# A change to a kernel

A Trainium2 kernel in Tile. Each change is traced through the code before it is run; then its result is given, and at the end why.

## The inputs

From the reference program:

~~~python
D_MODEL = 1024
BATCH = 1
SEQ = 256
DEPTH = 2
D_FF = 2816
NORM_EPS = 1e-6
LRU_WIDTH = 512
LRU_HEADS = 8
LRU_HEAD_DIM = LRU_WIDTH // LRU_HEADS
LRU_CONV_WIDTH = 4
LRU_C = 8.0
MLA_HEADS = 8
QK_NOPE_DIM = 64
QK_ROPE_DIM = 32
V_HEAD_DIM = 64
Q_LORA_RANK = 384
KV_LORA_RANK = 256
ROPE_THETA = 10000.0
Q_BLOCK = 128
CONV_CH = 512
CONV_WIDTH = 31
N_BRANCH = 3
IN_A = 2 * LRU_WIDTH
IN_B = Q_LORA_RANK + KV_LORA_RANK + QK_ROPE_DIM
IN_C = 2 * CONV_CH
IN_G = N_BRANCH * D_MODEL
D_IN = IN_A + IN_B + IN_C + IN_G
MAX_POS_OFFSET = 4096
N_HEADS = 16
HEAD_DIM = 64
ATTN_WIDTH = N_HEADS * HEAD_DIM
DILATED_PATTERNS = ((128, 1), (512, 4), (2048, 16))
N_GROUPS = len(DILATED_PATTERNS)
FOX_Q_BLOCK = 128
ROT_DIM = HEAD_DIM // 4
ROPE_THETA_2 = 500000.0
D_FF_2 = -(-8 * D_MODEL // (3 * 256)) * 256
RMS_EPS = 1e-6
NEG_INF = -1e30
N_MIXERS = 2
N_A_LAYERS = (DEPTH + 1) // 2
N_B_LAYERS = DEPTH // 2
_drawn_inputs = setup_inputs
def setup_inputs(seed=0):
    out = dict(first_inputs(seed))
    for name, value in second_inputs(seed + 1).items():
        if name != "x":
            out[name + "_2"] = value
    return out
def setup_inputs(seed=0):
    import zlib
    import numpy as np
    out = dict(_drawn_inputs(seed))
    spreads = {}
    factors = {'ffn1_norm': 3.658,
     'mix_norm': 2.968,
     'lru_b_gate': 8.0,
     'q_norm': 8.0,
     'kv_norm': 8.0,
     'conv_ln_g': 3.847,
     'conv_ln_b': 3.898,
     'ffn2_norm': 4.258,
     'a_norm_2': 6.989,
     'b_norm_2': 6.551,
     'ffn_norm_2': 2.667,
     'final_norm_2': 2.667}
    for name, (base, spread) in spreads.items():
        noise = np.random.default_rng([zlib.crc32(name.encode()), seed]).standard_normal(out[name].shape)
        drawn = base * np.exp(spread * noise) if base else spread * noise
        out[name] = __import__('jax').numpy.asarray(drawn.astype(out[name].dtype))
    for name, factor in factors.items():
        out[name] = (out[name] * factor).astype(out[name].dtype)
    return out
~~~

## The kernel

This version passes the check below. Parts that the changes do not touch are left out, as marked.

~~~python
import itertools
import math
from contextlib import ExitStack, nullcontext
import numpy as np
import concourse.bass as bass
import concourse.tile as tile
from concourse import mybir
from concourse.masks import make_identity
F32 = mybir.dt.float32
F32R = mybir.dt.float32r
BF16 = mybir.dt.bfloat16
I32 = mybir.dt.int32
AF = mybir.ActivationFunctionType
OP = mybir.AluOpType
AX = mybir.AxisListType
S = 256
# ... lines 17 to 25 left out
HD = 64
NEG = -1e30
EPS = 1e-6
COLS = 1024
# ... lines 30 to 51 left out
        for hf in range(2):
# ... lines 53 to 57 left out
    for hf in range(2):
# ... lines 59 to 61 left out
WSPEC = {
# ... lines 63 to 81 left out
    kt = WSPEC[name][0] // 128
# ... lines 83 to 93 left out
        V = W[l].reshape(K // 128, 128, W.shape[2])
# ... lines 95 to 124 left out
    return np.ascontiguousarray(np.concatenate(parts, axis=1))
# ... lines 126 to 133 left out
def _constants():
    t = np.arange(128)[:, None]
    s = np.arange(128)[None, :]
    masks = np.zeros((128, 4, 3, 128), np.float32)
# ... lines 138 to 149 left out
    tri = (t <= s).astype(f32)
    n = np.arange(256)
    pos = [n, (n % 64) * 4 + n // 64, (n % 16) * 16 + n // 16]
    pos = np.stack([q.reshape(2, 128)[i] for q in pos for i in range(2)], axis=1).astype(f32)
    misc = np.concatenate([np.tile(freq, (128, 1)), pos, tri], axis=1)
    return masks.reshape(128, 4 * 384), np.ascontiguousarray(misc.astype(f32))
FM_AT = 56
TM_AT = {256: 8}
RINGS = {
# ... lines 159 to 166 stand in the diff
        self.pool, self.rest = pool, rest
    def tile(self, shape, dtype, name, **kw):
        n = math.prod(shape[1:])
        size = mybir.dt.size(dtype)
        if self.rest is not None and dtype is not F32R:
            return self.rest.tile(list(shape), dtype, name=name, **kw)
        per = self.LINE // size
        if n % per == 0:
            return self.pool.tile(list(shape), dtype, name=name, **kw)
        flat = self.pool.tile([shape[0], -(-n // per) * per], dtype, name=name, **kw)[:, :n]
        if len(shape) == 2:
            return flat
        names = "abcd"[:len(shape) - 1]
        return flat.rearrange(f"p ({' '.join(names)}) -> p {' '.join(names)}", **dict(zip(names, shape[1:])))
class K:
    def __init__(self, ctx, tc, A):
        self.ctx, self.tc, self.nc, self.A = ctx, tc, tc.nc, A
        self.n = 0
        P = lambda n, b=1, **k: Pool(ctx.enter_context(tc.tile_pool(name=n, bufs=b, **k)))
        self.const = P("const")
        self.const.pool.tile([128, 32], F32, name="lead")
        self.xp = P("xp")
        self.wp = P("wp", 3)
        self.sp = ctx.enter_context(tc.tile_pool(name="sp", bufs=2))
        self.sp.tile([128, 48], F32, name="lead2", bufs=1)
        pp = P("pp", space=bass.MemoryType.PSUM)
# ... lines 193 to 198 stand in the diff
        self.used = dict.fromkeys(self.rings, 0)
    def ring(self, role):
        if role not in self.rings:
            role = "q"
        r = self.rings[role]
        self.used[role] += 1
        return r[(self.used[role] - 1) % len(r)]
    def mm(self):
        return self.bank[:, self.ring("m"), :]
# ... lines 208 to 210 left out
    def pt(self, role="q"):
        return self.bank[:, self.ring(role), :]
# ... lines 213 to 222 left out
    def consts(self):
        nc, A, c = self.nc, self.A, self.const
        self.x = self.xp.tile([128, 2, D], F32, name="x")
        self.ident = c.tile([128, 128], F32, name="ident")
# ... lines 227 to 233 left out
        self.XH = self.xp.tile([128, 8, S], F32R, name="XH")
        self.XL = self.xp.tile([128, 8, S], F32R, name="XL")
        self.half = c.tile([128, 4], F32, name="half")
        for i, v in enumerate((-0.5, 0.5, 0.5, 1.0)):
            nc.vector.memset(self.half[:, i:i + 1], v)
        self.identb = c.tile([128, 128], BF16, name="identb")
        self.masks = c.tile([128, 4, 384], BF16, name="masks")
        self.misc = c.tile([128, 30 + 128], F32, name="misc")
        self.tri = self.misc[:, 30:]
        self.ones = c.tile([128, 128], F32, name="ones")
        self.cos = c.tile([128, 2, 40], F32, name="cos")
        self.sin = c.tile([128, 2, 40], F32, name="sin")
# ... lines 246 to 252 stand in the diff
        nc.vector.tensor_copy(self.identb, self.ident)
        nc.vector.memset(self.ones, 1.0)
        es, p = self.scoped("cst")
        for i in range(2):
            m = bufs[1 + i][:, :768]
            nc.gpsimd.dma_start(m, A["masks"][:, 768 * i:768 * i + 768])
            nc.gpsimd.dma_start(self.masks[:, 2 * i:2 * i + 2].rearrange("p a b -> p (a b)"), m)
# ... lines 260 to 275 left out
        src = ang
        for c in (c1, c2, c3):
            nc.vector.scalar_tensor_tensor(r, k, -c, src, op0=OP.mult, op1=OP.add)
            src = r
# ... lines 280 to 286 left out
    def slab(self, name, l, chunk, k0, n, at=0):
        nc = self.nc
        w = WSPEC[name][1][chunk][1]
        ap = self.A[name]
        off = _offset(name, l, chunk, k0)
        with self.tc.high_priority():
            raw = self.wp.tile([128, COLS], F32, name="raw", bufs=5)
            H, L = (self.wp.tile([128, COLS + 64], F32R, name=n, bufs=3)[:, at:] for n in "HL")
            nw = n * w
            with self.tc.issue_after(self.ahead.ins):
                nc.sync.dma_start(raw[:, :nw], bass.AP(tensor=ap.tensor, offset=ap.offset + off, ap=[[nw, 128], [1, nw]]))
            self.slabs += 1
            after = self.splits[3 if self.slabs == 1 else 7] if self.slabs in (1, 2) else None
            with self.tc.issue_after(after[0].ins) if after else nullcontext():
                nc.scalar.copy(H[:, :nw], raw[:, :nw])
            with self.tc.issue_after(after[1].ins) if after else nullcontext():
# ... lines 303 to 308 stand in the diff
        kt = WSPEC[name][0] // 128
        ps = [[self.mm()[:, :w] for _ in range(2)] for w in ws]
        for (k0, n), ci in itertools.product(_kgroups(name, ws[0]), range(len(chunks))):
            H, L = self.slab(name, l, chunks[ci], k0, n, TM_AT.get(ws[ci], 0))
            for t in range(2):
                for k in range(n):
# ... lines 315 to 323 stand in the diff
        kt = WSPEC[name][0] // 128
        ps = [self.mm2() for _ in chunks]
        for k0, n in _kgroups(name, 256):
            for chunk, p in zip(chunks, ps):
                H, L = self.slab(name, l, chunk, k0, n, FM_AT)
                for k in range(n):
# ... lines 330 to 338 stand in the diff
        for k in range(0, n, 2):
            m = min(2, n - k)
# ... lines 341 to 347 stand in the diff
                if const is None:
                    nc.scalar.copy(h, p)
                    nc.vector.tensor_sub(lo, p, h.bitcast(F32))
                else:
                    nc.scalar.activation(h, p, AF.Copy, scale=const)
                    nc.vector.scalar_tensor_tensor(lo, p, const, h.bitcast(F32), op0=OP.mult, op1=OP.subtract)
            else:
                for j in range(m):
                    g = gain[:, ko + k + j:ko + k + j + 1]
                    h, lo, pj = OH[:, ko + k + j, :], OL[:, ko + k + j, :], p[:, j, :]
                    if dil > 1:
                        h, lo = (z.rearrange("p (c i) -> p c i", c=dil) for z in (h, lo))
                        pj = pj.rearrange("p (i c) -> p c i", c=dil)
                    self.splits.append((nc.scalar.activation(h, pj, AF.Copy, scale=g),
                                        nc.vector.scalar_tensor_tensor(lo, pj, g, h.bitcast(F32), op0=OP.mult, op1=OP.subtract)))
# ... lines 363 to 420 left out
        for _ in range(2):
# ... lines 422 to 432 left out
    def ffn(self, gain, w1, w2, l, scale, aside=None):
# ... lines 434 to 438 left out
        HH, HL = (p.tile([128, 22, S], F32R, name=n) for n in ("HH", "HL"))
        hb = [p.tile([128, 2, 512], F32, name=f"h{i}") for i in range(2)]
        tb = [p.tile([128, 2, 512], F32, name=f"t{i}") for i in range(2)]
        late = []
# ... lines 443 to 481 left out
    def rope(self, tmp, dst, src, n, c0, w):
        nc = self.nc
        m = 2 * n * w
        tmp = [tmp[:, m * i:m * i + m].rearrange("p (t n w) -> p t n w", t=2, n=n) for i in range(4)]
        shape = [128, 2, n, w]
        cs = self.cos[:, :, None, c0:c0 + w].to_broadcast(shape)
        sn = self.sin[:, :, None, c0:c0 + w].to_broadcast(shape)
        x1, x2 = src[:, :, :, :w], src[:, :, :, w:2 * w]
        nc.vector.tensor_mul(tmp[0], x1, cs)
        nc.vector.tensor_mul(tmp[1], x2, sn)
        nc.vector.tensor_mul(tmp[2], x2, cs)
        nc.vector.tensor_mul(tmp[3], x1, sn)
        nc.vector.tensor_sub(dst[:, :, :, :w], tmp[0], tmp[1])
        nc.vector.tensor_add(dst[:, :, :, w:2 * w], tmp[2], tmp[3])
    def attend(self, ap, qk, mask, v, nm, den, o, act, local):
        nc = self.nc
        n = 2 if local else 3
        keys = (0, 1) if local else (0, 1, 0)
        sc = self.pt("s")[:, :128 * n]
# ... lines 501 to 511 stand in the diff
        P = ap.tile([128, 384], F32, name="P", bufs=2 if act else 3)[:, :128 * n]
        for t, a, b, k in spans:
            nc.vector.tensor_reduce(nm[t], sc[:, 128 * a:128 * b], axis=AX.X, op=OP.max, negate=True)
# ... lines 515 to 526 stand in the diff
            ops = []
            if w == 64:
# ... lines 529 to 535 stand in the diff
                ops = [qk[0:64, :], qk[64:128, :]]
            else:
                for j in range(2):
# ... lines 539 to 545 stand in the diff
                    ops.append(qk[:w, :])
            if stats is None:
                nm = ap.tile([128, 2, 2], F32, name="nm", bufs=3)
                den = ap.tile([128, 2, 2], F32, name="den", bufs=3)
            else:
                nm, den = (x[:, :, h:h + 2] for x in stats)
            o = self.pt("o")[:, :256].rearrange("p (t h d) -> p t h d", h=2, t=2)
            for j in range(2):
                self.attend(ap, ops[j], mask, v[:, :, h + j, :], [nm[:, t, j:j + 1] for t in range(2)],
                            [den[:, t, j:j + 1] for t in range(2)], [o[:, t, j, :] for t in range(2)], act, local)
            store(h, o, nm, den)
    def normalized(self, ap, OH, OL, ko):
        nc = self.nc
        def store(h, o, nm, den):
            rd = ap.tile([128, 2, 2], F32, name="rd", bufs=2)
            O = ap.tile([128, 2, 2, HD], F32, name="O", bufs=2)
            nc.vector.reciprocal(rd, den)
            nc.vector.tensor_mul(O, o, rd[:, :, :, None].to_broadcast([128, 2, 2, HD]))
            self.transpose_split(O.rearrange("p t h d -> p t (h d)"), 0, 1, OH, OL, ko + h // 2)
        return store
    def bcast(self, dst, r):
# ... lines 567 to 573 stand in the diff
        nc, x, A = self.nc, self.x, self.A
        self.psum("wide")
        es, p = self.scoped("mix")
        V = lambda n: self.vec(n, l)
        r = self.norm(V("mix_norm"))
        XH, XL = self.XH, self.XL
        bB = p.tile([128, 672], F32, name="bB")
        self.row(bB, A["b_in"], l * 5792 + 1024, 672)
        wg = p.tile([128, 4, 2, 128], F32, name="wg")
# ... lines 583 to 603 left out
        pb = p.tile([128, 2, 672], F32, name="pb")
# ... lines 605 to 609 left out
        cs = p.tile([128, 4, S], F32, name="cs")
# ... lines 611 to 614 left out
        acc = p.tile([128, 4, S], F32, name="acc")
        ta = p.tile([128, 2, S], F32, name="ta")
        tb = p.tile([128, 2, S], F32, name="tb")
        xa = p.tile([128, 4, S], F32, name="xa")
# ... lines 619 to 685 left out
        def queries(c):
            ps, = self.tm("w_uq", l, [c], cqH, cqL)
            for t in range(2):
                nc.scalar.activation(q[:, t, 4 * c:4 * c + 4, :].rearrange("p h d -> p (h d)"), ps[t], AF.Copy, scale=rqs[:, t:t + 1])
        def keys(c):
            ps, = self.tm("w_ukv", l, [c], ckH, ckL)
            for t in range(2):
                pv = ps[t].rearrange("p (h d) -> p h d", h=4)
                nc.scalar.activation(kf[:, t, 4 * c:4 * c + 4, :NOPE], pv[:, :, :NOPE], AF.Copy, scale=rr[:, 1, t:t + 1])
                nc.scalar.activation(v[:, t, 4 * c:4 * c + 4, :], pv[:, :, NOPE:], AF.Copy, scale=rr[:, 1, t:t + 1])
        def rope_q():
            self.rope(cs2, q[:, :, :, NOPE:], q[:, :, :, NOPE:], MH, 0, 16)
        def rope_k():
            self.rope(sq, kr, pb[:, :, None, QR + KVR:], 1, 0, 16)
            nc.vector.tensor_copy(kf[:, :, :, NOPE:], kr.to_broadcast([128, 2, MH, ROPE]))
# ... lines 701 to 707 stand in the diff
            nc.scalar.activation(rt, pg[:, 0], AF.Tanh, scale=0.5, bias=hv[:, 20 + c:21 + c])
            nc.scalar.activation(it, pg[:, 1], AF.Tanh, scale=0.5, bias=hv[:, 8 + c:9 + c])
            nc.vector.scalar_tensor_tensor(it, it, 1.0, xa[:, c], op0=OP.add, op1=OP.mult)
            nc.scalar.activation(aT, rt, AF.Exp, scale=sneg[:, c:c + 1], bias=sneg[:, c:c + 1])
            nc.scalar.activation(th, rt, AF.Tanh, scale=spos[:, c:c + 1], bias=spos[:, c:c + 1])
            nc.scalar.activation(a2, aT, AF.Square)
            nc.vector.scalar_tensor_tensor(a2, a2, 1.0, th, op0=OP.add, op1=OP.mult)
        def lru():
# ... lines 716 to 720 left out
            nc.scalar.activation(yaH, xa, AF.Copy, scale=0.25)
            nc.vector.scalar_tensor_tensor(yaL, xa, 0.25, yaH.bitcast(F32), op0=OP.mult, op1=OP.subtract)
        def pump(n):
            for c, tap in taps[:n]:
                nc.vector.scalar_tensor_tensor(acc[:, c], cpad[:, c, tap:tap + S], dww[:, tap, c:c + 1], acc[:, c],
                                               op0=OP.mult, op1=OP.add)
            del taps[:n]
        mean = rb
# ... lines 729 to 735 stand in the diff
        rl = p.tile([128, 2], F32, name="rl")
        def conv_var():
# ... lines 738 to 744 stand in the diff
            self.bcast(mean, rl)
            nc.vector.tensor_mul(acc, acc, mean[:, None, :].to_broadcast([128, 4, S]))
            for c in range(4):
                nc.scalar.activation(cs[:, c], acc[:, c], AF.Tanh, scale=hv[:, 12 + c:13 + c], bias=hv[:, 16 + c:17 + c])
                nc.scalar.activation(acc[:, c], acc[:, c], AF.Identity, scale=V("lng")[:, c:c + 1], bias=V("lnb")[:, c:c + 1])
                nc.vector.scalar_tensor_tensor(acc[:, c], cs[:, c], 1.0, acc[:, c], op0=OP.add, op1=OP.mult)
                nc.scalar.activation(ycH[:, c], acc[:, c], AF.Copy, scale=0.5)
                nc.vector.scalar_tensor_tensor(ycL[:, c], acc[:, c], 0.5, ycH[:, c].bitcast(F32), op0=OP.mult, op1=OP.subtract)
        bg = {}
        def gate(b, i, n):
# ... lines 755 to 760 left out
            ps, = self.tm("w_in", l, [10 + 2 * i + n], XH, XL)
# ... lines 762 to 764 left out
        def combine(name, b, YH, YL, n, bias=None):
# ... lines 766 to 796 left out
        self.transpose_split(M, 0, 8, XH, XL, 0, const=0.5)
        self.out_proj("w_out", l, XH, XL)
        es.close()
    def out_proj(self, name, l, OH, OL):
        nc, x = self.nc, self.x
        if name != "w_out":
            self.psum("wide")
        ps = self.tm(name, l, [0, 1], OH, OL)
        for c in range(2):
            for t in range(2):
                xs = x[:, t, 512 * c:512 * c + 512]
                nc.vector.tensor_add(xs, ps[c][t], xs)
# ... lines 809 to 814 left out
    def final_norm(self, out):
        nc, x, g, xg = self.nc, self.x, self.gain, self.xg
        r = [self.norm_scale(t) for t in range(2)]
        for h in range(2):
            hs = slice(512 * h, 512 * h + 512)
            for t in range(2):
                nc.vector.tensor_mul(xg[:, t, hs], x[:, t, hs], g[:, hs])
        for t in range(2):
            for h in range(2):
                xs = xg[:, t, 512 * h:512 * h + 512]
                if h:
                    nc.vector.tensor_scalar(xs, xs, r[t], None, op0=OP.mult)
                else:
# ... lines 828 to 834 stand in the diff
        v = p.tile([128, 2, 8, HD], F32, name="v", bufs=2)
        for i, (dst, s) in enumerate(((q, r8), (k, r), (v, r))):
            ps, = self.tm(name, 0, [c0 + i], *(X or (self.XH, self.XL)))
            if i == 0 and scales is not None:
                scales()
            for t in range(2):
# ... lines 841 to 853 stand in the diff
        rg = p.tile([128, 3, 2], F32, name="rg")
        r8 = p.tile([128, 3, 2], F32, name="r8")
        one = p.tile([128, 1], F32, name="one")
        def scales():
            self.bcast(rows[:, 0], r)
            for g, dil in ((1, 4), (2, 16)):
                nc.vector.tensor_copy(rows[0:1, g].rearrange("p (c i) -> p c i", c=dil),
                                      rows[0:1, 0].rearrange("p (i c) -> p c i", c=dil))
# ... lines 862 to 868 stand in the diff
            nc.vector.tensor_scalar(r8, rg, HD ** -0.5, None, op0=OP.mult)
            nc.vector.tensor_scalar(one, r8[:, 2, 0:1], 1.0, 1.0, op0=OP.min, op1=OP.max)
        def copy(i, dst, src):
            if i:
                nc.vector.tensor_scalar(dst, src, one, None, op0=OP.mult)
            else:
                nc.scalar.activation(dst, src, AF.Copy, scale=one)
        def reorder():
            for i, X in enumerate((self.XH, self.XL)):
                for h in range(2):
                    hs = slice(4 * h, 4 * h + 4)
                    copy(i, XN[i][:, hs].rearrange("p k (i c) -> p k i c", c=4),
                         X[:, hs].bitcast(F32).rearrange("p k (c i) -> p k i c", c=4))
                    copy(i, XP[i][:, hs].rearrange("p k (c i) -> p k c i", c=16),
                         XN[i][:, hs].bitcast(F32).rearrange("p k (i c) -> p k c i", c=16))
            scale_x(one)
        W = 8 * HD + 16
        dram = es.enter_context(self.tc.tile_pool(name="dram", bufs=2, space=bass.MemoryType.DRAM))
# ... lines 887 to 943 stand in the diff
        self.psum("wide")
        es, p = self.scoped("fox")
        r = self.norm(self.vec("b_norm", 0))
        r8 = p.tile([128, 2], F32, name="r8")
        nc.vector.tensor_scalar(r8, r, HD ** -0.5, None, op0=OP.mult)
# ... lines 949 to 952 left out
        def forget():
            e = p.tile([128, 2, NH], F32, name="e")
            ps, = self.tm("b_w_in_2", 0, [6], self.XH, self.XL)
            for t in range(2):
                nc.vector.scalar_tensor_tensor(z[:, t], ps[t], r[:, t:t + 1], bf, op0=OP.mult, op1=OP.add)
            nc.vector.scalar_tensor_tensor(e, z, -1.0, z, op0=OP.mult, op1=OP.max)
            nc.scalar.activation(e, e, AF.Exp, scale=-1.0)
            l1p = self.log1p_exp(p, e.rearrange("p t h -> p (t h)"), 2 * NH, "lf")
# ... lines 961 to 969 stand in the diff
        for hf in range(2):
            q, k, v = self.qkv(p, "b_w_in_2", 3 * hf, r, r8, HD + 2, after_q=None if hf else forget)
            if hf == 0:
                running()
                self.psum("heads")
            ch = cum[:, :, 8 * hf:8 * hf + 8]
            nc.vector.tensor_copy(q[:, :, :, HD], ch)
            nc.vector.memset(q[:, :, :, HD + 1], 1.0)
# ... lines 978 to 983 left out
def body(tc, A, stages=STAGES):
    with ExitStack() as ctx:
# ... lines 986 to 988 left out
        if stages[0] != "f1":
            with tc.tile_pool(name="setup", bufs=1) as p:
# ... lines 991 to 1025 left out
def kernel(**inputs):
# ... lines 1027 to 1030 left out
    A = {n: nc.dram_tensor("in_" + n, a.shape, mybir.dt.from_np(a.dtype), kind="ExternalInput").ap()
         for n, a in arrays.items()}
    A["out"] = nc.dram_tensor("out_0", (1, S, D), F32, kind="ExternalOutput").ap()
# ... lines 1034 to 1037 left out
~~~

## The check

Each version is built for the chip and then run in the instruction-level simulator with its race detector on. The run must end, and the outputs must be finite and agree with the reference within bounds. A version can fail by a data race, a semaphore race, a deadlock, NaN or inf, wrong values, a read of memory that it has not written, or a refusal by the build. The simulator fills memory that was never written with NaN and refuses most reads of bytes that still belong to an earlier tile. Tile gives a tile its slot at its first write; tiles of one tag take their slots in the order in which the code first writes them, while other ready work may be reordered; a deadlock over slots is found when the kernel is built.

## Change 1, to the kernel above

~~~diff
--- before.py
+++ after.py
@@ -159,8 +159,21 @@
     "last": {"m": (4, 5, 6, 7), "q": (3, 0, 1, 2)},
     "wide": {"m": (0, 1, 2, 3), "M": (0, 2), "q": (4, 5, 6, 7)},
     "heads": {"m": (0, 1, 2), "q": (3, 4, 5, 6, 7)},
-    "pairs": {"m": (0, 1, 2), "q": (3, 6), "s": (4, 5), "o": (7,)},
+    "pipe": {"m": (0, 1), "q": (2, 3, 6), "s": (4, 5), "o": (7,)},
 }
+class InOrder:
+    def __init__(self, tc):
+        self.tc, self.last, self.on = tc, None, False
+    def _next(self, ins):
+        if self.on:
+            self.tc.add_manual_dep(ins.ins, self.last.ins.name,
+                                   mybir.DependencyInfo(mybir.DependencyClass.NoSync, mybir.DependencyReason.DATA),
+                                   reason="in order")
+        self.last = ins
+    def matmul(self, *args, **kw):
+        self._next(self.tc.nc.tensor.matmul(*args, **kw))
+    def transpose(self, *args, **kw):
+        self._next(self.tc.nc.tensor.transpose(*args, **kw))
 class Pool:
     LINE = 256
     def __init__(self, pool, rest=None):
@@ -193,6 +206,8 @@
         self.bank = pp.tile([128, 8, 512], F32, name="bank")
         self.psum("wide")
         self.slabs = 0
+        self.pe = InOrder(tc)
+        self.now, self.jobs = 0, []
         self.splits = []
     def psum(self, mode):
         self.rings = RINGS[mode]
@@ -246,7 +261,7 @@
         for _ in range(WARM):
             p = self.pt()
             for i in range(4):
-                nc.tensor.matmul(p[:, 128 * i:128 * i + 128], self.ident, self.ident, start=True, stop=True)
+                self.pe.matmul(p[:, 128 * i:128 * i + 128], self.ident, self.ident, start=True, stop=True)
     def consts2(self, bufs):
         nc, A = self.nc, self.A
         nc.gpsimd.dma_start(self.misc, A["misc"])
@@ -303,6 +318,12 @@
                 nc.vector.tensor_sub(L[:, :nw], raw[:, :nw], H[:, :nw].bitcast(F32))
         v = lambda t: t[:, :nw].rearrange("p (k c) -> p k c", k=n)
         return v(H), v(L)
+    def post(self, delay, job):
+        self.jobs.append((self.now + delay, job))
+    def tick(self):
+        self.now += 1
+        if self.jobs and self.jobs[0][0] <= self.now:
+            self.jobs.pop(0)[1]()
     def tm(self, name, l, chunks, XH, XL):
         nc = self.nc
         ws = [WSPEC[name][1][c][1] for c in chunks]
@@ -315,9 +336,11 @@
                     a, z = k0 + k == 0, k0 + k == kt - 1
                     xh, xl = (X[:, k0 + k, 128 * t:128 * t + 128] for X in (XH, XL))
                     p = ps[ci][t]
-                    nc.tensor.matmul(p, xh, H[:, k, :], start=a, stop=False)
-                    nc.tensor.matmul(p, xh, L[:, k, :], start=False, stop=False)
-                    nc.tensor.matmul(p, xl, H[:, k, :], start=False, stop=z)
+                    self.pe.matmul(p, xh, H[:, k, :], start=a, stop=False)
+                    self.pe.matmul(p, xh, L[:, k, :], start=False, stop=False)
+                    self.pe.matmul(p, xl, H[:, k, :], start=False, stop=z)
+            if k0 + n < kt:
+                self.tick()
         return ps
     def fm(self, name, l, chunks, XH, XL):
         nc = self.nc
@@ -330,9 +353,9 @@
                     a, z = k0 + k == 0, k0 + k == kt - 1
                     for j in range(2):
                         wh, wl = H[:, k, 128 * j:128 * j + 128], L[:, k, 128 * j:128 * j + 128]
-                        nc.tensor.matmul(p[:, j, :], wh, XH[:, k0 + k, :], start=a, stop=False)
-                        nc.tensor.matmul(p[:, j, :], wl, XH[:, k0 + k, :], start=False, stop=False)
-                        nc.tensor.matmul(p[:, j, :], wh, XL[:, k0 + k, :], start=False, stop=z)
+                        self.pe.matmul(p[:, j, :], wh, XH[:, k0 + k, :], start=a, stop=False)
+                        self.pe.matmul(p[:, j, :], wl, XH[:, k0 + k, :], start=False, stop=False)
+                        self.pe.matmul(p[:, j, :], wh, XL[:, k0 + k, :], start=False, stop=z)
         return ps
     def transpose_split(self, src, k0, n, OH, OL, ko, gain=None, const=None, dil=1):
         nc = self.nc
@@ -341,7 +364,7 @@
             p = self.pt()[:, :m * S].rearrange("p (k s) -> p k s", k=m)
             for j in range(m):
                 for t in range(2):
-                    nc.tensor.transpose(p[:, j, 128 * t:128 * t + 128],
+                    self.pe.transpose(p[:, j, 128 * t:128 * t + 128],
                                         src[:, t, 128 * (k0 + k + j):128 * (k0 + k + j + 1)], self.ident)
             if gain is None:
                 h, lo = OH[:, ko + k:ko + k + m, :], OL[:, ko + k:ko + k + m, :]
@@ -501,11 +524,11 @@
         spans = ((0, 0, 1, 0), (1, 1, 2, 1)) if local else ((1, 0, 2, 0), (0, 2, 3, 0))
         c = 0 if local or mask else 1
         def product(t, a, b, k, **flags):
-            nc.tensor.matmul(sc[:, 128 * a:128 * b], qk[:, 128 * t:128 * t + 128],
+            self.pe.matmul(sc[:, 128 * a:128 * b], qk[:, 128 * t:128 * t + 128],
                              qk[:, 256 + 128 * k:256 + 128 * (k + b - a)], **flags)
         if c:
             product(1, 0, 1, 0, start=True, stop=True)
-        nc.tensor.matmul(sc[:, 128 * c:], self.identb, self.masks[:, mask, 128 * c:128 * n], start=True, stop=False)
+        self.pe.matmul(sc[:, 128 * c:], self.identb, self.masks[:, mask, 128 * c:128 * n], start=True, stop=False)
         for t, a, b, k in spans:
             s = max(a, c) - a
             product(t, a + s, b, k + s, start=False, stop=b == n)
@@ -515,12 +538,12 @@
             nc.scalar.activation(P[:, 128 * a:128 * b], sc[:, 128 * a:128 * b], AF.Exp, bias=nm[t], accum_out=den[t])
         tp = self.pt("t")[:, :128 * n]
         for b in range(n):
-            nc.tensor.transpose(tp[:, 128 * b:128 * b + 128], P[:, 128 * b:128 * b + 128], self.ident)
+            self.pe.transpose(tp[:, 128 * b:128 * b + 128], P[:, 128 * b:128 * b + 128], self.ident)
         PT = ap.tile([128, 384], F32, name="PT", bufs=2 if act else 3)[:, :128 * n]
         (nc.scalar.copy if act else nc.vector.tensor_copy)(PT, tp)
         for t, a, b, k in spans:
             for i in range(a, b):
-                nc.tensor.matmul(o[t], PT[:, 128 * i:128 * i + 128], v[:, keys[i], :], start=i == a, stop=i == b - 1)
+                self.pe.matmul(o[t], PT[:, 128 * i:128 * i + 128], v[:, keys[i], :], start=i == a, stop=i == b - 1)
     def heads(self, ap, which, q, k, w, mask, v, store, act=False, local=False, stats=None):
         nc = self.nc
         for h in which:
@@ -529,7 +552,7 @@
                 p = self.pt()
                 for i, src in enumerate((q, k)):
                     for t in range(2):
-                        nc.tensor.transpose(p[:, 256 * i + 128 * t:256 * i + 128 * t + 128],
+                        self.pe.transpose(p[:, 256 * i + 128 * t:256 * i + 128 * t + 128],
                                             src[:, t, h:h + 2, :].rearrange("p h d -> p (h d)"), self.ident)
                 qk = ap.tile([128, 512], F32, name="qk", bufs=2)
                 nc.scalar.copy(qk, p)
@@ -539,7 +562,7 @@
                     p = self.pt()
                     for i, src in enumerate((q, k)):
                         for t in range(2):
-                            nc.tensor.transpose(p[:w, 256 * i + 128 * t:256 * i + 128 * t + 128],
+                            self.pe.transpose(p[:w, 256 * i + 128 * t:256 * i + 128 * t + 128],
                                                 src[:, t, h + j, :], self.ident)
                     qk = ap.tile([128, 512], F32, name="qk", bufs=2)
                     nc.scalar.copy(qk[:w, :], p[:w, :])
@@ -567,7 +590,7 @@
         nc = self.nc
         p = self.pt()[:, :S]
         for t in range(2):
-            nc.tensor.matmul(p[:, 128 * t:128 * t + 128], r[:, t:t + 1].to_broadcast([128, 128]), self.ident,
+            self.pe.matmul(p[:, 128 * t:128 * t + 128], r[:, t:t + 1].to_broadcast([128, 128]), self.ident,
                              start=True, stop=True)
         nc.scalar.copy(dst, p)
     def mixer(self, l):
@@ -701,7 +724,7 @@
         def lru_gate(c):
             pg = self.pt().rearrange("p (s n) -> p s n", s=2)
             for s in range(2):
-                nc.tensor.matmul(pg[:, s], wg[:, c, s], xa[:, c], start=True, stop=True)
+                self.pe.matmul(pg[:, s], wg[:, c, s], xa[:, c], start=True, stop=True)
             rt = p.tile([128, S], F32, name="rt", bufs=1)
             th = rb
             aT, it, a2 = at4[:, c], it4[:, c], cs[:, c]
@@ -729,7 +752,7 @@
         def conv_norm():
             pm = self.pt()[:, :S]
             for c in range(4):
-                nc.tensor.matmul(pm, self.ones, acc[:, c], start=c == 0, stop=c == 3)
+                self.pe.matmul(pm, self.ones, acc[:, c], start=c == 0, stop=c == 3)
             nc.scalar.activation(mean, pm, AF.Copy, scale=1.0 / CC)
             nc.vector.tensor_sub(acc, acc, mean[:, None, :].to_broadcast([128, 4, S]))
             nc.scalar.activation(cs, acc, AF.Square)
@@ -738,7 +761,7 @@
             pv = self.pt()[:, :2]
             for t in range(2):
                 for c in range(4):
-                    nc.tensor.matmul(pv[:, t:t + 1], cs[:, c, 128 * t:128 * t + 128], self.ones[:, 0:1], start=c == 0, stop=c == 3)
+                    self.pe.matmul(pv[:, t:t + 1], cs[:, c, 128 * t:128 * t + 128], self.ones[:, 0:1], start=c == 0, stop=c == 3)
             nc.vector.tensor_scalar(rl, pv, 1.0 / CC, EPS, op0=OP.mult, op1=OP.add)
             self.pow_rs(rl, rl)
         def conv_out():
@@ -828,7 +851,7 @@
                     nc.scalar.activation(xs, xs, AF.Copy, scale=r[t])
                 nc.sync.dma_start(out[0, 128 * t:128 * t + 128, 512 * h:512 * h + 512], xs)
         self.fin[0].close()
-    def qkv(self, p, name, c0, r, r8, w, X=None, scales=None, after_q=None):
+    def qkv(self, p, name, c0, r, r8, w, X=None, scales=None, after_q=None, each=None):
         nc = self.nc
         q = p.tile([128, 2, 8, w], F32, name="q", bufs=2)
         k = p.tile([128, 2, 8, w], F32, name="k", bufs=2)
@@ -841,13 +864,14 @@
                 nc.scalar.activation(dst[:, t, :, :HD], ps[t].rearrange("p (h d) -> p h d", h=8), AF.Copy, scale=s[:, t:t + 1])
             if i == 0 and after_q is not None:
                 after_q()
+            if each is not None:
+                each(i, (q, k, v)[i], q, k, v)
+            self.tick()
         return q, k, v
     def dilated(self):
         nc = self.nc
         r, scale_x = self.norm_twice("final_norm", self.vec("final_norm", 0), self.vec("a_norm", 0), 4)
         es, p = self.scoped("dil")
-        OH = p.tile([128, 8, S], F32R, name="OH")
-        OL = p.tile([128, 8, S], F32R, name="OL")
         XN = [p.tile([128, 8, S], F32R, name=f"XN{i}") for i in range(2)]
         XP = [p.tile([128, 8, S], F32R, name=f"XP{i}") for i in range(2)]
         rows = p.tile([128, 3, S], F32, name="rows")
@@ -862,7 +886,7 @@
             pr = self.pt()[:, :4]
             for g in (1, 2):
                 for t in range(2):
-                    nc.tensor.matmul(pr[:, 2 * (g - 1) + t:2 * (g - 1) + t + 1], rows[0:1, g, 128 * t:128 * t + 128],
+                    self.pe.matmul(pr[:, 2 * (g - 1) + t:2 * (g - 1) + t + 1], rows[0:1, g, 128 * t:128 * t + 128],
                                      self.ones[0:1, 0:1], start=True, stop=True)
             nc.vector.tensor_copy(rg[:, 0], r)
             nc.vector.tensor_copy(rg[:, 1:].rearrange("p g t -> p (g t)"), pr)
@@ -887,57 +911,187 @@
         NM = [{0: p.tile([128, 2, 8], F32, name=f"NM{hf}")} for hf in range(2)]
         DN = [{0: p.tile([128, 2, 8], F32, name=f"DN{hf}")} for hf in range(2)]
         Y = {}
+        OH, OL = XP
+        def front(q, k, qk, h):
+            pb = self.pt()
+            for i, src in enumerate((q, k)):
+                for t in range(2):
+                    self.pe.transpose(pb[:, 256 * i + 128 * t:256 * i + 128 * t + 128],
+                                      src[:, t, h:h + 2, :].rearrange("p h d -> p (h d)"), self.ident)
+            nc.scalar.copy(qk, pb)
+        def banded(g, dil, hf, q, k):
+            X = p.tile([128, 2, W], F32, name="X", bufs=2)
+            Xv = X[:, :, :8 * HD].rearrange("p t (h d) -> p t h d", h=8)
+            nm, den = X[:, :, 8 * HD:8 * HD + 8], X[:, :, 8 * HD + 8:]
+            qk, P, PT = {}, {}, {}
+            def T(i):
+                qk[i] = [p.tile([128, 512], F32, name="qk", bufs=4) for _ in range(2)]
+                for j in range(2):
+                    front(q, k, qk[i][j], 4 * i + 2 * j)
+            def SC(i):
+                P[i] = p.tile([128, 2, 2, 2, 128], F32, name="P", bufs=2)
+                for j in range(2):
+                    sc = self.pt("s")
+                    self.pe.matmul(sc, self.identb, self.masks[:, 1 + g, None, :256].to_broadcast([128, 2, 256]),
+                                   start=True, stop=False)
+                    sc = sc.rearrange("p (h t c) -> p h t c", h=2, t=2)
+                    for e in range(2):
+                        w = qk[i][j][64 * e:64 * e + 64]
+                        for t in range(2):
+                            self.pe.matmul(sc[:, e, t], w[:, 128 * t:128 * t + 128], w[:, 256 + 128 * t:384 + 128 * t],
+                                           start=False, stop=e == t == 1)
+                    h = 4 * i + 2 * j
+                    nc.vector.tensor_reduce(nm[:, :, h:h + 2].rearrange("p t h -> p h t"), sc, axis=AX.X, op=OP.max, negate=True)
+                    for e in range(2):
+                        for t in range(2):
+                            nc.scalar.activation(P[i][:, j, e, t], sc[:, e, t], AF.Exp, bias=nm[:, t, h + e:h + e + 1],
+                                                 accum_out=den[:, t, h + e:h + e + 1])
+            def U(i):
+                PT[i] = p.tile([128, 2, 2, 2, 128], F32, name="PT", bufs=2)
+                for j in range(2):
+                    tp = self.pt().rearrange("p (h t c) -> p h t c", h=2, t=2)
+                    for e in range(2):
+                        for t in range(2):
+                            self.pe.transpose(tp[:, e, t], P[i][:, j, e, t], self.ident)
+                    nc.vector.tensor_copy(PT[i][:, j], tp)
+            def V(i, v):
+                o = self.pt("o").rearrange("p (t h d) -> p t h d", t=2, h=4)
+                for j in range(2):
+                    for e in range(2):
+                        for t in range(2):
+                            self.pe.matmul(o[:, t, 2 * j + e, :], PT[i][:, j, e, t], v[:, t, 4 * i + 2 * j + e, :], start=True, stop=True)
+                nc.scalar.copy(Xv[:, :, 4 * i:4 * i + 4, :], o)
+            def leave():
+                T = dram.tile([S, W], F32, name=f"T{g}")
+                c = dil // 2
+                for t in range(2):
+                    nc.gpsimd.dma_start(T.rearrange("(i c) w -> c i w", c=dil)[c * t:c * t + c], X[:, t, :])
+                y = p.tile([128, 2, W], F32, name=f"Y{g}", bufs=2)
+                nc.gpsimd.dma_start(y, T.rearrange("(t p) w -> p t w", p=128))
+                Y[g, hf] = y[:, :, :8 * HD].rearrange("p t (h d) -> p t h d", h=8)
+                NM[hf][g] = y[:, :, 8 * HD:8 * HD + 8]
+                DN[hf][g] = y[:, :, 8 * HD + 8:]
+            early = [lambda: T(0), lambda: (T(1), SC(0)), lambda: (U(0), SC(1))]
+            return early, lambda v: [lambda: (V(0, v), U(1)), lambda: (V(1, v), leave())]
+        def full(hf, q, k):
+            nm, den = NM[hf][0], DN[hf][0]
+            qk, P, PT, O = {}, {}, {}, {}
+            spans = ((1, 0, 2, 0), (0, 2, 3, 0))
+            keys = (0, 1, 0)
+            def T(i):
+                qk[i] = p.tile([128, 512], F32, name="qk", bufs=4)
+                front(q, k, qk[i], 2 * i)
+            def SC(i):
+                P[i] = p.tile([128, 2, 2, 2, 128], F32, name="P", bufs=2).rearrange("p a b c d -> p (a b c d)")[:, :768].rearrange("p (h c) -> p h c", h=2)
+                for e in range(2):
+                    sc = self.pt("s")[:, :384]
+                    w = qk[i][64 * e:64 * e + 64]
+                    self.pe.matmul(sc, self.identb, self.masks[:, 1], start=True, stop=False)
+                    for t, a, b, c in spans:
+                        self.pe.matmul(sc[:, 128 * a:128 * b], w[:, 128 * t:128 * t + 128],
+                                       w[:, 256 + 128 * c:256 + 128 * (c + b - a)], start=False, stop=b == 3)
+                    h = 2 * i + e
+                    for t, a, b, c in spans:
+                        nc.vector.tensor_reduce(nm[:, t, h:h + 1], sc[:, 128 * a:128 * b], axis=AX.X, op=OP.max, negate=True)
+                        nc.scalar.activation(P[i][:, e, 128 * a:128 * b], sc[:, 128 * a:128 * b], AF.Exp, bias=nm[:, t, h:h + 1],
+                                             accum_out=den[:, t, h:h + 1])
+            def U(i):
+                PT[i] = p.tile([128, 2, 2, 2, 128], F32, name="PT", bufs=2).rearrange("p a b c d -> p (a b c d)")[:, :768].rearrange("p (h c) -> p h c", h=2)
+                for e in range(2):
+                    tp = self.pt()[:, :384]
+                    for b in range(3):
+                        self.pe.transpose(tp[:, 128 * b:128 * b + 128], P[i][:, e, 128 * b:128 * b + 128], self.ident)
+                    nc.vector.tensor_copy(PT[i][:, e], tp)
+            def V(i, v):
+                o = self.bank[:, 7, 256 * (i % 2):256 * (i % 2) + 256].rearrange("p (t h d) -> p t h d", t=2, h=2)
+                for e in range(2):
+                    for t, a, b, c in spans:
+                        for n in range(a, b):
+                            self.pe.matmul(o[:, t, e, :], PT[i][:, e, 128 * n:128 * n + 128], v[:, keys[n], 2 * i + e, :],
+                                           start=n == a, stop=n == b - 1)
+                hs = slice(2 * i, 2 * i + 2)
+                N, Dn = NM[hf], DN[hf]
+                m = p.tile([128, 2, 2], F32, name="m", bufs=2)
+                w = p.tile([128, 3, 2, 2], F32, name="w", bufs=2)
+                d = p.tile([128, 3, 2, 2], F32, name="d", bufs=2)
+                nc.vector.tensor_tensor(m, N[0][:, :, hs], N[1][:, :, hs], op=OP.min)
+                nc.vector.tensor_tensor(m, m, N[2][:, :, hs], op=OP.min)
+                for g in range(3):
+                    nc.vector.tensor_sub(w[:, g], m, N[g][:, :, hs])
+                nc.scalar.activation(w, w, AF.Exp)
+                for g in range(3):
+                    nc.vector.tensor_mul(d[:, g], w[:, g], Dn[g][:, :, hs])
+                nc.vector.tensor_add(m, d[:, 0], d[:, 1])
+                nc.vector.tensor_add(m, m, d[:, 2])
+                nc.vector.reciprocal(m, m)
+                nc.vector.tensor_mul(w, w, m[:, None].to_broadcast([128, 3, 2, 2]))
+                Os = [p.tile([128, 2, 2, HD], F32, name=f"O{g}", bufs=2 if g else 3) for g in range(3)]
+                for g in (1, 2, 0):
+                    src = Y[g, hf][:, :, hs, :] if g else o
+                    nc.vector.tensor_mul(Os[g], src, w[:, g, :, :, None].to_broadcast([128, 2, 2, HD]))
+                nc.vector.tensor_add(Os[1], Os[1], Os[2])
+                nc.vector.tensor_add(Os[0], Os[0], Os[1])
+                O[i] = Os[0].rearrange("p t h d -> p t (h d)")
+            def R(i):
+                pb = self.bank[:, 4:6, 384:512]
+                for t in range(2):
+                    self.pe.transpose(pb[:, t], O[i][:, t], self.ident)
+                h, lo = (z[:, 4 * hf + i].rearrange("p (t s) -> p t s", t=2) for z in (OH, OL))
+                nc.scalar.copy(h, pb)
+                nc.vector.tensor_sub(lo, pb, h.bitcast(F32))
+            early = [lambda: T(0), lambda: (T(1), SC(0)), lambda: (U(0), T(2), SC(1))]
+            return early, lambda v: [lambda: (V(0, v), U(1), T(3), SC(2)), lambda: (V(1, v), U(2), SC(3)),
+                                     lambda: (V(2, v), R(0), U(3)), lambda: (V(3, v), R(1)), lambda: R(2), lambda: R(3)]
         for gi, (g, dil) in enumerate(((1, 4), (2, 16), (0, 1))):
             for hf in range(2):
-                q, k, v = self.qkv(p, "a_w_in_2", 6 * gi + 3 * hf, rg[:, g], r8[:, g], HD, X=(XN, None, XP)[g],
-                                   **({} if gi or hf else {"scales": scales, "after_q": reorder}))
-                if gi == hf == 0:
-                    self.psum("pairs")
-                for a in (q, k):
-                    rt = p.tile([128, 512], F32, name="rt", bufs=2)
-                    self.rope(rt, a, a, 8, 16 + 8 * g, 8)
-                if g:
-                    X = p.tile([128, 2, W], F32, name="X", bufs=2)
-                    Xv = X[:, :, :8 * HD].rearrange("p t (h d) -> p t h d", h=8)
-                    def keep(h, o, nm, den, Xv=Xv):
-                        nc.scalar.copy(Xv[:, :, h:h + 2, :], o)
-                    self.heads(p, range(0, 8, 2), q, k, 64, 1 + g, v, keep, local=True,
-                               stats=(X[:, :, 8 * HD:8 * HD + 8], X[:, :, 8 * HD + 8:]))
-                    T = dram.tile([S, W], F32, name=f"T{g}")
-                    c = dil // 2
-                    for t in range(2):
-                        nc.gpsimd.dma_start(T.rearrange("(i c) w -> c i w", c=dil)[c * t:c * t + c], X[:, t, :])
-                    y = p.tile([128, 2, W], F32, name=f"Y{g}", bufs=2)
-                    nc.gpsimd.dma_start(y, T.rearrange("(t p) w -> p t w", p=128))
-                    Y[g, hf] = y[:, :, :8 * HD].rearrange("p t (h d) -> p t h d", h=8)
-                    NM[hf][g] = y[:, :, 8 * HD:8 * HD + 8]
-                    DN[hf][g] = y[:, :, 8 * HD + 8:]
-                    continue
-                def merge(h, o, nm, den, NM=NM[hf], DN=DN[hf], hf=hf):
-                    hs = slice(h, h + 2)
-                    m = p.tile([128, 2, 2], F32, name="m", bufs=2)
-                    w = p.tile([128, 3, 2, 2], F32, name="w", bufs=2)
-                    d = p.tile([128, 3, 2, 2], F32, name="d", bufs=2)
-                    nc.vector.tensor_tensor(m, NM[0][:, :, hs], NM[1][:, :, hs], op=OP.min)
-                    nc.vector.tensor_tensor(m, m, NM[2][:, :, hs], op=OP.min)
-                    for g in range(3):
-                        nc.vector.tensor_sub(w[:, g], m, NM[g][:, :, hs])
-                    nc.scalar.activation(w, w, AF.Exp)
-                    for g in range(3):
-                        nc.vector.tensor_mul(d[:, g], w[:, g], DN[g][:, :, hs])
-                    nc.vector.tensor_add(m, d[:, 0], d[:, 1])
-                    nc.vector.tensor_add(m, m, d[:, 2])
-                    nc.vector.reciprocal(m, m)
-                    nc.vector.tensor_mul(w, w, m[:, None].to_broadcast([128, 3, 2, 2]))
-                    O = [p.tile([128, 2, 2, HD], F32, name=f"O{g}", bufs=2) for g in range(3)]
-                    for g in (1, 2, 0):
-                        src = Y[g, hf][:, :, hs, :] if g else o
-                        nc.vector.tensor_mul(O[g], src, w[:, g, :, :, None].to_broadcast([128, 2, 2, HD]))
-                    nc.vector.tensor_add(O[1], O[1], O[2])
-                    nc.vector.tensor_add(O[0], O[0], O[1])
-                    self.transpose_split(O[0].rearrange("p t h d -> p t (h d)"), 0, 1, OH, OL, 4 * hf + h // 2)
-                self.heads(p, range(0, 8, 2), q, k, 64, 1, v, merge, stats=(NM[hf][0], DN[hf][0]))
-        self.out_proj("a_w_out_2", 0, OH, OL)
+                rest = []
+                def each(i, a, q, k, v, g=g, dil=dil, hf=hf, gi=gi, rest=rest):
+                    if i < 2:
+                        rt = p.tile([128, 512], F32, name="rt", bufs=2)
+                        self.rope(rt, a, a, 8, 16 + 8 * g, 8)
+                    if i == 0 and gi == hf == 0:
+                        self.pe.on = True
+                    if i == 1:
+                        early, late = banded(g, dil, hf, q, k) if g else full(hf, q, k)
+                        rest.append(late)
+                        for n, job in enumerate(early):
+                            self.post(3 + n, job)
+                    if i == 2:
+                        if gi == hf == 0:
+                            self.psum("pipe")
+                        for job in rest[0](v):
+                            self.post(2, job)
+                self.qkv(p, "a_w_in_2", 6 * gi + 3 * hf, rg[:, g], r8[:, g], HD, X=(XN, None, XP)[g], each=each,
+                         **({} if gi or hf else {"scales": scales, "after_q": reorder}))
+        name = "a_w_out_2"
+        def add(c, ps):
+            for t in range(2):
+                xs = self.x[:, t, 512 * c:512 * c + 512]
+                nc.vector.tensor_add(xs, ps[t], xs)
+        def slab_products(c, k0, ps, a, z):
+            H, L = self.slab(name, 0, c, k0, 2)
+            for k in range(2):
+                for t in range(2):
+                    xh, xl = (Z[:, k0 + k, 128 * t:128 * t + 128] for Z in (OH, OL))
+                    self.pe.matmul(ps[t], xh, H[:, k, :], start=a and k == 0, stop=False)
+                    self.pe.matmul(ps[t], xh, L[:, k, :], start=False, stop=False)
+                    self.pe.matmul(ps[t], xl, H[:, k, :], start=False, stop=z and k == 1)
+        for c in range(2):
+            ps = [self.bank[:, t] for t in range(2)]
+            for k0 in (0, 2):
+                slab_products(c, k0, ps, k0 == 0, k0 == 2)
+                if k0 == 2:
+                    add(c, ps)
+                self.tick()
+        acc = [[self.bank[:, 2 * c + t] for t in range(2)] for c in range(2)]
+        for k0 in (4, 6):
+            for c in range(2):
+                slab_products(c, k0, acc[c], k0 == 4, k0 == 6)
+                if k0 == 6:
+                    add(c, acc[c])
+                self.tick()
+        assert not self.jobs
+        self.pe.on = False
         es.close()
     def fox(self):
         nc = self.nc
@@ -961,9 +1115,9 @@
             nc.vector.scalar_tensor_tensor(z, z, 0.0, l1p.rearrange("p (t h) -> p t h", t=2), op0=OP.min, op1=OP.subtract)
         def running():
             pc = self.pt()[:, :2 * NH].rearrange("p (t h) -> p t h", t=2)
-            nc.tensor.matmul(pc[:, 0], self.tri, z[:, 0], start=True, stop=True)
-            nc.tensor.matmul(pc[:, 1], self.ones, z[:, 0], start=True, stop=False)
-            nc.tensor.matmul(pc[:, 1], self.tri, z[:, 1], start=False, stop=True)
+            self.pe.matmul(pc[:, 0], self.tri, z[:, 0], start=True, stop=True)
+            self.pe.matmul(pc[:, 1], self.ones, z[:, 0], start=True, stop=False)
+            self.pe.matmul(pc[:, 1], self.tri, z[:, 1], start=False, stop=True)
             nc.vector.tensor_copy(cum, pc)
         OH = p.tile([128, 8, S], F32R, name="OH")
         OL = p.tile([128, 8, S], F32R, name="OL")
~~~

### Trace

1. Hunks in order.
- RINGS: "pairs" becomes "pipe": m (0,1), q (2,3,6), s (4,5), o (7). `InOrder` adds a NoSync edge between consecutive PE instructions while `on`.
- `__init__`: `self.pe`, `now`, `jobs`.
- WARM, `fm`, `transpose_split`, `attend`, `heads`, `bcast`, mixer, `scales`, `running`: `nc.tensor` becomes `self.pe`, same operands.
- `post`/`tick`: a job queue, at most one pop per tick; `tm` ticks after each non-final slab.
- `qkv`: `each` hook and one tick per projection.
- `dilated`: OH, OL now alias XP; `banded` and `full` jobs with tags qk (4), P (2), PT (2), X, O0 (3); fixed banks 7 and 4:6; a hand-written output projection on banks 0 to 3.

2. Tick count. `_kgroups` is left out. `raw` holds 1024 columns and a chunk of 8 heads is 512 wide, so at most 2 k-tiles fit a slab; `slab_products` uses 2. With kt = 8 that gives 3 ticks in `tm` plus 1 in `qkv`: 12 per block. Relative to a block: `each(1)` at now 7 posts due 10, 11, 12; `each(2)` at now 11 posts due 13. E0 runs at tick 10, E1 at 11, E2 at 12, late jobs from 13.

3. Queue drain. Banded late jobs run at ticks 1, 2 of the next block, full late jobs at 1 to 6, all before the next posts at 7. After block 5 six jobs remain, and the projection has 4 + 4 ticks, so `assert not self.jobs` holds. `leave()` of the last banded block runs in block 4, before any full V reads `Y[g, hf]`, `NM`, `DN`.

4. Are OH/OL written before they are read? Block 4's R(0..3) run at ticks 3 to 6 of block 5 and fill k = 0..3. Block 5's R(0), R(1) run at projection ticks 3, 4, R(2) at 5, R(3) at 6. Slabs k0 = 4 are traced after ticks 4 and 5 and need k = 4, 5; slabs k0 = 6 follow ticks 6 and 7 and need k = 6, 7. Each write precedes its read. XP is last read by blocks 2 and 3 (`(XN, None, XP)[g]`, g = 2), so the alias overwrites dead data.

5. The switch `self.psum("pipe")` happens at `each(2)` of block 0, after E0 (tick 10) and E1 (tick 11) were traced under the earlier mode. Which mode that is lies in omitted lines. Under "last" v accumulates in m banks 4..7 and T, SC use q banks 3, 0, 1, 2; under "wide" the two sets are likewise disjoint, and `ring` maps "s" to "q". No open group is cleared.

6. Banks during "pipe". `tm` holds 0, 1; jobs use 2 to 7. R writes `bank[:, 4:6, 384:512]` while full SC uses columns :384. R(0) first runs after SC(3) was traced, in both blocks, and block 4's R(3) precedes block 5's SC(0). V(i) writes one half of bank 7 and multiplies `o` out within the same job, so the next `start=True` clears bits only. In the projection `acc[1]` takes banks 2, 3 after tick 5; the last `self.pt()` user, U(3), ran at tick 3.

7. Slots. qk, banded: T(0) 2 tiles, T(1) 2 tiles, readers SC(0), SC(1) done by tick 12; four slots suffice. P: SC(0) slot A, SC(1) slot B after U(0); full SC(2) follows U(1), and U(0) freed A. PT: U(2) follows V(1), V(0) freed its slot. O0: V(3) is the fourth tile, R(0) ran one job earlier, `bufs=2 if g else 3` covers it. q, k: full T(3) reads block 4's pair at tick 1 of block 5, which writes the second slot. v is read until tick 4 of the next block, again with two slots. Every release depends only on earlier-traced PE work, so the in-order chain forms no cycle.

8. Values. `masks[:, 1 + g, None, :256]` is the old local mask repeated for two heads; the old `attend` layout (t at columns 128t, keys at 256 + 128t) is kept. `nm` rearranged "p h t" matches `sc` (h, t). V reads `v[:, t, ...]`, equal to keys (0, 1). The full path keeps mask 1, the spans and keys (0, 1, 0). Nothing differs here.

9. Banded SC neighbours on PE. `w = qk[i][j][64 * e:64 * e + 64]`: e = 0 takes both operands from partitions 0..63, e = 1 from 64..127. The Trainium skill, "TensorE: Matmul & The Clock Gate", states that the row tile follows the operands' start partition and that matmuls in distinct row groups run concurrently. All four products go to one `sc = self.pt("s")`, one bank, columns 0, 128 (e = 0) and 256, 384 (e = 1), each on 128 output partitions. The matmul (e = 0, t = 1) is followed directly by (e = 1, t = 0).

10. Does anything separate those two? The Trainium skill, "PSUM — Partial Sum Buffer", states that different row tiles may not access one bank at the same time, that software must synchronise them, and that such a pair raises the collision error. `_next` adds `DependencyClass.NoSync`: issue order, no wait. The two outputs are disjoint columns, so no data dependency links them, and Tile gives two TensorE writes into one bank queue order only, without covering row tiles. No other engine touches the bank until `tensor_reduce`, which follows all four. The pair stays unsynchronised in every banded SC, first at tick 11 of block 0.

11. The old code and the full path. `attend` called `self.pt("s")` once per head, so the two row tiles wrote banks 4 and 5 apart. Full `SC` keeps `self.pt("s")` inside `for e`, one bank per row tile, and a bank's reuse waits on its readers. Only `banded` merges them.

12. Space. Removed: OH, OL, 16384 bytes per partition, old qk 4096, P 4608, PT 4608; 29696. Added: qk 8192, P 8192, PT 8192, one more O0 slot 1024; 25600. The pool shrinks.

13. Operands. PSUM writes are fp32 matmuls and transposes; `tensor_sub(lo, pb, ...)` has one PSUM input; OH/OL remain F32R. The accumulation flags in `slab_products` start at k0 = 0 and 4 and stop at 2 and 6, and each half is added to x once.

14. Weighing. Queue, slots, aliasing, space and values close in steps 3 to 8, 12 and 13, given the 4-slab count of step 2. The fault of steps 9 and 10 is present on every schedule, since the chain makes the two row-tile matmuls adjacent. It should be met at the first banded SC, in bank ring use of block 0, and be reported as a PSUM bank conflict between unordered TensorE writes; a builder refusal of the same pair is the second possibility.

Verdict before the run: it fails with a data race (chance of passing: 27 in 100).

### Result

The version failed with a data race.

~~~text
PsumBankConflict: PSUM bank conflict (core 0): PE WRITE(bank_72) and the earlier PE WRITE(bank_72) both use PSUM bank 5, partitions 0-31, and nothing orders them: the earlier instruction is PE instruction #6306 and engine PE is only synchronized with PE instructions through #6278. PSUM collision: two Tensor Engine matmuls from different row tiles (stationary operands at SBUF partitions 0 and 64, tiling mode 64x128) write the same PSUM bank quadrant (partitions 0-127 and 0-127) without ordering. The PE array runs different row tiles of one tiling mode concurrently; on trn2 this is NRT error 1004 (PSUM_COLLISION) at 4 or more fp32 columns per matmul and silently wrong sums at 1-2 columns.
Prior Instruction I-10564 :  PE Matmult out=[dt.float32@bank_72_set+2688:[[4096, 128], [1, 128]]] in=[dt.float32@qk_10519_set+384:[[512, 64], [1, 128]], dt.float32@qk_10519_set+128:[[512, 64], [1, 128]]] start_tensor_calc=False stop_tensor_calc=False tile_size=(64, 128) tile_position=(0, 0) 
Current Instruction I-10565 :  PE Matmult out=[dt.float32@bank_72_set+2816:[[4096, 128], [1, 128]]] in=[dt.float32@qk_10519_set+33024:[[512, 64], [1, 128]], dt.float32@qk_10519_set+32768:[[512, 64], [1, 128]]] start_tensor_calc=False stop_tensor_calc=False tile_size=(64, 128) tile_position=(64, 0) 
~~~

## Trying a fix

Steps 9 and 10 found it: I-10564, qk partition 0, and I-10565, partition 64, are `(e = 0, t = 1)` and `(e = 1, t = 0)` in one `sc`, bank 5. Each head needs its own `self.pt("s")`, as full `SC` has.

~~~diff
--- before.py
+++ after.py
@@ -932,19 +932,17 @@
                 P[i] = p.tile([128, 2, 2, 2, 128], F32, name="P", bufs=2)
                 for j in range(2):
-                    sc = self.pt("s")
-                    self.pe.matmul(sc, self.identb, self.masks[:, 1 + g, None, :256].to_broadcast([128, 2, 256]),
-                                   start=True, stop=False)
-                    sc = sc.rearrange("p (h t c) -> p h t c", h=2, t=2)
                     for e in range(2):
+                        sc = self.pt("s")[:, :256]
+                        self.pe.matmul(sc, self.identb, self.masks[:, 1 + g, :256], start=True, stop=False)
+                        sc = sc.rearrange("p (t c) -> p t c", t=2)
                         w = qk[i][j][64 * e:64 * e + 64]
                         for t in range(2):
-                            self.pe.matmul(sc[:, e, t], w[:, 128 * t:128 * t + 128], w[:, 256 + 128 * t:384 + 128 * t],
-                                           start=False, stop=e == t == 1)
-                    h = 4 * i + 2 * j
-                    nc.vector.tensor_reduce(nm[:, :, h:h + 2].rearrange("p t h -> p h t"), sc, axis=AX.X, op=OP.max, negate=True)
-                    for e in range(2):
+                            self.pe.matmul(sc[:, t], w[:, 128 * t:128 * t + 128], w[:, 256 + 128 * t:384 + 128 * t],
+                                           start=False, stop=t == 1)
+                        h = 4 * i + 2 * j + e
+                        nc.vector.tensor_reduce(nm[:, :, h], sc, axis=AX.X, op=OP.max, negate=True)
                         for t in range(2):
-                            nc.scalar.activation(P[i][:, j, e, t], sc[:, e, t], AF.Exp, bias=nm[:, t, h + e:h + e + 1],
-                                                 accum_out=den[:, t, h + e:h + e + 1])
+                            nc.scalar.activation(P[i][:, j, e, t], sc[:, t], AF.Exp, bias=nm[:, t, h:h + 1],
+                                                 accum_out=den[:, t, h:h + 1])
             def U(i):
                 PT[i] = p.tile([128, 2, 2, 2, 128], F32, name="PT", bufs=2)
~~~

Each bank now receives the products of one row tile, and its next use waits for the `tensor_reduce` and `activation` readers. SBUF space is unchanged. A `SC` job takes four ring turns instead of two, so a bank returns sooner, but its readers depend only on earlier PE work and no cycle follows. The main remaining risk is a later fault in the full blocks or the split projection, which the stopped run never reached. Chance of passing: 80 in 100.

The patched version passed the check.

The run confirms that the bank sharing was the fault and that the full blocks and split projection pass; the patched version was not run on a chip. It cures the fault but gives up the mask matmul and `tensor_reduce` shared by two heads, and some overlap of `j = 1` scores with `j = 0` readers. "Each head needs its own" is too strong: heads with the same `e` share a row tile and could share a bank.

## Why change 1 failed

The Trainium skill, "PSUM — Partial Sum Buffer", decides it: different row tiles may not write one bank at the same time, and software must synchronise them. Before the change the same operand halves stood in `heads`, protected by `attend`, which takes `self.pt("s")` once per head. At 128 fp32 columns per matmul a chip would raise PSUM_COLLISION, status 1004, wherever the two overlap, by that page and the message.

The trace in hindsight. Steps 9 and 10 decided it and hold: they named the adjacent pair and the `NoSync` edge. The result settles step 14's doubt: the build accepted the kernel and the simulator reported the conflict. Steps 2 and 3 inferred the tick counts with `_kgroups` left out; `assert not self.jobs` held at build. Step 5 rested on the unprinted earlier mode. The message names bank 5 but not the block: bank 5 is among the q banks of "wide" and the s banks of "pipe", but not among the q banks of "last". The mode and the count of q turns before block 0's first SC rest on left-out lines, so the claim of the first banded SC stays unconfirmed. The pass of the patched version, with queue, slots and the XP alias unchanged, agrees with steps 3, 4 and 7.

To carry over. When a change packs several matmuls into one PSUM bank, compare the start partitions of their SBUF operands and their tiling modes: different row tiles of one tiling mode writing the same quadrant of one bank need separate banks, a real wait or an explicit drain, since issue order and disjoint columns do not separate them.
